# A change to a kernel

A Trainium2 kernel in Tile for eight cores. Each change is traced through the code before it is run; then its result is given, and at the end why.

## The inputs

From the reference program:

~~~python
D_MODEL = 1024
BATCH = 1
SEQ = 256
DEPTH = 1
CHUNK = 64
CONV_DIM = D_MODEL // 2
CONV_WIDTH = 3
ATTN_HEADS = 8
HEAD_DIM = 64
ATTN_DIM = ATTN_HEADS * HEAD_DIM
Q_BLOCK = 128
IN_SPLITS = (CONV_DIM, CONV_DIM, CONV_DIM, ATTN_DIM, ATTN_DIM, ATTN_DIM, ATTN_HEADS, D_MODEL, D_MODEL)
IN_COLS = sum(IN_SPLITS)
N_EXPERTS = 32
TOP_K = 4
D_FF = D_MODEL
SWIGLU_ALPHA = 1.702
SWIGLU_LIMIT = 7.0
ROUTE_BLOCK = 256
RMS_EPS = 1e-5
kernel_name = "hybrid_gated_conv_fox_moe_block"
_drawn_inputs = setup_float32
def setup_float32(seed: int = 0) -> dict:
    key = jax.random.key(0)
    ks = jax.random.split(key, 16)
    f32 = jnp.float32
    nrm = lambda k, shp, s: jax.random.normal(k, shp, f32) * s
    return {
        "x": nrm(ks[0], (BATCH, SEQ, D_MODEL), 1.0),
        "g_mix": 1.0 + nrm(ks[1], (D_MODEL,), 0.02),
        "w_in": nrm(ks[2], (D_MODEL, IN_COLS), D_MODEL ** -0.5),
        "conv_w": nrm(ks[3], (CONV_WIDTH, CONV_DIM), CONV_WIDTH ** -0.5),
        "b_f": 3.0 + nrm(ks[4], (ATTN_HEADS,), 0.5),
        "w_conv_o": nrm(ks[5], (CONV_DIM, D_MODEL), CONV_DIM ** -0.5),
        "w_attn_o": nrm(ks[6], (ATTN_DIM, D_MODEL), ATTN_DIM ** -0.5),
        "w_out": nrm(ks[7], (D_MODEL, D_MODEL), D_MODEL ** -0.5),
        "g_ffn": 1.0 + nrm(ks[8], (D_MODEL,), 0.02),
        "w_router": nrm(ks[9], (D_MODEL, N_EXPERTS), D_MODEL ** -0.5),
        "b_router": nrm(ks[10], (N_EXPERTS,), 0.01),
        "w_gate_up": nrm(ks[11], (N_EXPERTS, D_MODEL, 2 * D_FF), D_MODEL ** -0.5),
        "b_gate_up": nrm(ks[12], (N_EXPERTS, 2 * D_FF), 0.01),
        "w_down": nrm(ks[13], (N_EXPERTS, D_FF, D_MODEL), D_FF ** -0.5),
        "b_down": nrm(ks[14], (N_EXPERTS, D_MODEL), 0.01),
        "g_final": 1.0 + nrm(ks[15], (D_MODEL,), 0.02),
    }
def setup_float32(seed=0):
    import zlib
    import numpy as np
    out = dict(_drawn_inputs(seed))
    spreads = {}
    factors = {'b_gate_up': 8.0, 'b_down': 8.0, 'g_final': 2.861}
    for name, (base, spread) in spreads.items():
        noise = np.random.default_rng([zlib.crc32(name.encode()), seed]).standard_normal(out[name].shape)
        drawn = base * np.exp(spread * noise) if base else spread * noise
        out[name] = __import__('jax').numpy.asarray(drawn.astype(out[name].dtype))
    for name, factor in factors.items():
        out[name] = (out[name] * factor).astype(out[name].dtype)
    return out
def setup_inputs():
    return {k: jnp.asarray(v).astype(jnp.bfloat16) for k, v in setup_float32(0).items()}
~~~

## The kernel

This version passes the check below.

~~~python
import numpy as np
import ml_dtypes
import concourse.bass as bass
import concourse.tile as tile
from concourse import mybir
ALL = ("core_a", "core_b", "hbm")
F32 = mybir.dt.float32
BF = mybir.dt.bfloat16
U32 = mybir.dt.uint32
ALU = mybir.AluOpType
AF = mybir.ActivationFunctionType
AX = mybir.AxisListType
GROUPS = [list(range(8))]
D = 1024
S = 256
NE = 4
CAP = 64
def input_shard_spec():
    return {
        "conv_w": (None, ALL),
        "b_f": (ALL,),
        "w_conv_o": (None, ALL),
        "w_attn_o": (None, ALL),
        "w_out": (None, ALL),
        "w_router": (ALL, None),
        "w_gate_up": (ALL, None, None),
        "b_gate_up": (ALL, None),
        "w_down": (ALL, None, None),
        "b_down": (ALL, None),
    }
def _constants():
    p = np.arange(128)
    ident = np.eye(128, dtype=np.float32)
    mask = np.where(p[None, :] <= p[:, None], 0.0, -1e30)
    k = np.arange(256)
    nu = np.where(p[:, None] <= k[None, :], -1.0, 0.0)
    strict = np.where(p[:, None] < p[None, :], 1.0, 0.0)
    perm = np.zeros((128, 256), np.float32)
    for pp in range(16):
        for t in range(2):
            for q in range(3):
                perm[pp * 6 + t * 3 + q, pp * 8 + t * 4 + q] = 1.0
            perm[pp * 2 + t, 128 + pp * 8 + t * 4 + 3] = 1.0
    iota = np.broadcast_to(np.arange(1.0, CAP + 1), (128, CAP))
    cbf = np.concatenate([ident, mask, nu, strict, perm, iota], axis=1).astype(ml_dtypes.bfloat16)
    blk = np.where(p[:, None] // 4 == p[None, :] // 4, 1.0 / D, 0.0)
    tab = np.zeros((8, 128, 140), np.float32)
    for r in range(8):
        tab[r, :, 0:128] = blk
        tab[r, :, 128:132] = 4 * r + np.arange(4)
        oh = ident[:, 16 * r : 16 * r + 16].astype(ml_dtypes.bfloat16)
        tab[r, :, 132:140] = np.ascontiguousarray(oh).view(np.float32)
    return cbf, tab
def kernel(tc, ins, outs):
    nc = tc.nc
    out = outs[0][:, :, :]
    ins = {k: a[tuple(slice(None) for _ in a.shape)] for k, a in ins.items()}
    v, s, g, pe, sy = nc.vector, nc.scalar, nc.gpsimd, nc.tensor, nc.sync
    cbf_np, tab_np = _constants()
    cbf_d = nc.inline_tensor(cbf_np, name="cbf")
    tab_d = nc.inline_tensor(tab_np, name="tab")
    x = ins["x"][0]
    w_in = ins["w_in"]
    SP = mybir.EngineType.SP
    with (
        tc.sbuf_pool(name="c", bufs=1) as c,
        tc.sbuf_pool(name="w", bufs=27) as wp,
        tc.sbuf_pool(name="t", bufs=2) as tp,
        tc.psum_pool(name="ps", bufs=4) as ps,
    ):
        pid = sy.partition_id()
        pid_g = g.partition_id()
        def t1(shape, dt, name):
            return c.tile(shape, dt, name=name)
        x_sb = t1([128, 2, D], BF, "x_sb")
        cbf = t1([128, 960], BF, "cbf_sb")
        bf_sb = t1([128, 1], BF, "bf_sb")
        vecs = t1([24, 128], BF, "vecs")
        wm = t1([128, 8, 648], BF, "wm")
        woc = t1([128, 8, 128], BF, "woc")
        wo = t1([128, 8, 128], BF, "wo")
        xs = t1([128, 2, 128], BF, "xs")
        wr = t1([128, 32], BF, "wr")
        br = t1([128, 32], BF, "br")
        tab = t1([128, 140], F32, "tab")
        bgu = t1([64, 128], BF, "bgu")
        bd = t1([NE, D], BF, "bd")
        gfin = t1([128, 256], BF, "gfin")
        ones = t1([128, 128], BF, "ones")
        nh = t1([128, 2], F32, "nh")
        up = t1([128, 258], F32, "up")
        sel = t1([128, 1032], BF, "sel")
        v.memset(vecs[:], 0.0)
        s.dma_start(out=vecs[0:8, :], in_=ins["g_mix"].rearrange("(k p) -> k p", p=128))
        s.dma_start(out=vecs[8:16, :], in_=ins["g_ffn"].rearrange("(k p) -> k p", p=128))
        g.dma_start(out=vecs[18:21, 64:128], in_=ins["conv_w"])
        g.dma_start(out=bf_sb[:], in_=ins["b_f"].partition_broadcast(128))
        g.dma_start(out=vecs[16:17, :], in_=ins["g_ffn"].rearrange("(k p) -> k p", p=128)[bass.ds(pid_g, 1), :])
        v.memset(ones[:], 1.0)
        v.memset(nh[:], -0.5)
        v.memset(up[64:128, 0:2], 0.0)
        v.memset(sel[:], 0.0)
        w3 = w_in.rearrange("(k p) n -> p k n", p=128)
        def win(dst, n, src, mult):
            sy.dma_start(out=wm[:, :, dst : dst + n], in_=w3[:, :, bass.ds(pid * mult + src, n)])
        with tc.manual_schedule(engines={SP}):
            sy.dma_start(out=x_sb[:], in_=x.rearrange("(p t) d -> p t d", t=2))
            sy.dma_start(out=cbf[:], in_=cbf_d[:, :])
            win(640, 1, 3072, 1)
            win(576, 64, 2560, 64)
            win(0, 64, 1536, 64)
            win(64, 64, 512, 64)
            win(128, 64, 2048, 64)
            win(192, 64, 1024, 64)
            win(256, 64, 0, 64)
            win(320, 128, 3080, 128)
            win(448, 128, 4104, 128)
            sy.dma_start(out=woc[0:64], in_=ins["w_attn_o"].rearrange("(r p) n -> p r n", p=64))
            sy.dma_start(out=woc[64:128], in_=ins["w_conv_o"].rearrange("(r p) n -> p r n", p=64))
            sy.dma_start(out=wo[:], in_=ins["w_out"].rearrange("(k p) n -> p k n", p=128))
            sy.dma_start(out=wr[:], in_=ins["w_router"])
            hist = []
            def stream(shape, src):
                wt = wp.tile([128, 2048], BF, name="wt")
                n = shape[0] * shape[1]
                dst = wt[:, 0:n].rearrange("p (k n) -> p k n", k=shape[0])
                src = src.rearrange("(k p) n -> p k n", p=128)
                cut = 2 if len(hist) < 36 else 1
                back = 4 if cut == 2 else 3
                w = shape[1] // cut
                for j in range(cut):
                    i = sy.dma_start(out=dst[:, :, j * w : j * w + w], in_=src[:, :, j * w : j * w + w])
                    if len(hist) >= back:
                        tc.add_manual_dep(
                            i.ins,
                            hist[-back].ins.name,
                            mybir.DependencyInfo(mybir.DependencyClass.Sync, mybir.DependencyReason.DATA),
                            reason="few in flight",
                        )
                    hist.append(i)
                return dst
            def load_gu(e):
                gu_t[e] = [stream((1, 2048), ins["w_gate_up"][e, k * 128 : (k + 1) * 128, :])[:, 0, :] for k in range(8)]
            def load_dn(e):
                row = {}
                if e < NE - 1:
                    for j in range(4):
                        d = stream((2, 1024), ins["w_down"][e, j * 256 : (j + 1) * 256, :])
                        for i in range(2):
                            row[2 * j + i] = d[:, i, :]
                else:
                    for c0, c1, parts in ((0, 512, (4, 4)), (512, 768, (8,)), (768, 1024, (4, 2, 2))):
                        k0 = 0
                        for n in parts:
                            d = stream((n, c1 - c0), ins["w_down"][e, k0 * 128 : (k0 + n) * 128, c0:c1])
                            for i in range(n):
                                row[k0 + i, c0] = d[:, i, :]
                            k0 += n
                dn_t[e] = row
            gu_t, dn_t = {}, {}
            load_gu(0)
            for e in range(NE):
                if e + 1 < NE:
                    load_gu(e + 1)
                load_dn(e)
        ident = cbf[:, 0:128]
        mask = cbf[:, 128:256]
        nu = cbf[:, 256:512]
        strict = cbf[:, 512:640]
        perm = cbf[:, 640:896]
        iota = cbf[:, 896:960]
        blk = tab[:, 0:128]
        ids = tab[:, 128:132]
        oh16 = tab[:, 132:140].bitcast(BF)
        def psa(shape, dt=F32):
            return ps.tile(shape, dt, tag="a", name="psa")
        def psb(shape, dt=F32):
            return ps.tile(shape, dt, tag="b", name="psb")
        junk = t1([128, D], BF, "junk")
        junk2 = t1([128, D], BF, "junk2")
        ssq = t1([128, 2], F32, "ssq")
        s.activation(ssq[:], nh[:], AF.Exp)
        s.activation(junk[:], x_sb[:, 0, :], AF.Square, accum_out=ssq[:, 0:1])
        v.tensor_tensor_reduce(junk2[:], x_sb[:, 1, :], x_sb[:, 1, :], 1.0, 0.0, ALU.mult, ALU.add, ssq[:, 1:2])
        rs1 = t1([128, 2], F32, "rs1")
        v.tensor_scalar(rs1[:], ssq[:], 1.0 / D, 1e-5, ALU.mult, ALU.add)
        g.tensor_tensor(rs1[:], rs1[:], nh[:, 0:rs1.shape[1]], ALU.pow)
        g.tensor_copy(xs[:], x_sb[:, :, bass.ds(pid_g * 128, 128)])
        g.dma_start(out=br[:], in_=ins["b_router"].partition_broadcast(128))
        g.dma_start(out=tab[:], in_=tab_d[:, :, :].rearrange("r p e -> p r e")[:, bass.ds(pid_g, 1), :].rearrange("p r e -> p (r e)"))
        g.dma_start(out=bgu[:], in_=ins["b_gate_up"].rearrange("e (m p) -> (e m) p", p=128))
        g.dma_start(out=bd[:], in_=ins["b_down"])
        g.dma_start(
            out=gfin[:],
            in_=ins["g_final"].rearrange("(q c) -> q c", q=4).unsqueeze(0).to_broadcast([32, 4, 256]),
        )
        xn = t1([128, 2, D], BF, "xn")
        for t in range(2):
            v.tensor_scalar(xn[:, t, :], x_sb[:, t, :], rs1[:, t : t + 1], None, ALU.mult)
        vtp = psa([128, 24], BF)
        pe.transpose(vtp[:], vecs[:], ident[0:24, 0:24])
        vT = t1([128, 24], F32, "vT")
        v.tensor_copy(vT[:], vtp[:])
        gmf = vT[:, 0:8]
        gff = vT[:, 8:16]
        gfsf = vT[:, 16:17]
        bff = t1([128, 1], F32, "bff")[:]
        v.tensor_copy(bff, bf_sb[:])
        cwf = vT[:, 18:21]
        hT = t1([128, 8, 256], BF, "hT")
        for k2 in range(2):
            tr = psb([128, 4, 256], BF)
            for kk in range(4):
                for t in range(2):
                    k = k2 * 4 + kk
                    pe.transpose(tr[:, kk, t * 128 : (t + 1) * 128], xn[:, t, k * 128 : (k + 1) * 128], ident)
            for kk in range(4):
                k = k2 * 4 + kk
                ho = hT[:, k, :].rearrange("q (p t) -> q t p", t=2)
                hi = tr[:, kk, :].rearrange("q (t p) -> q t p", t=2)
                if kk % 2 == 0:
                    v.tensor_scalar(ho, hi, gmf[:, k : k + 1], None, ALU.mult)
                else:
                    s.activation(ho, hi, AF.Copy, scale=gmf[:, k : k + 1])
        vf = psb([128, 2, 65])
        for t in range(2):
            for k in range(8):
                pe.matmul(vf[:, t, :], hT[:, k, t * 128 : (t + 1) * 128], wm[:, k, 576:641], start=(k == 0), stop=(k == 7))
        def proj(c0):
            o = psa([128, 256])
            for k in range(8):
                pe.matmul(o[:], wm[:, k, c0 : c0 + 128], hT[:, k, :], start=(k == 0), stop=(k == 7))
            return o
        z = t1([128, 2], F32, "z")
        v.tensor_scalar(z[:], vf[:, :, 64], bff, None, ALU.add)
        az = t1([128, 2], F32, "az")
        v.scalar_tensor_tensor(az[:], z[:], -1.0, z[:], ALU.mult, ALU.max)
        ez = t1([128, 2], F32, "ez")
        s.activation(ez[:], az[:], AF.Exp, scale=-1.0)
        lz = t1([128, 2], F32, "lz")
        s.activation(lz[:], ez[:], AF.Ln, bias=1.0)
        lf = t1([128, 2], F32, "lf")
        v.scalar_tensor_tensor(lf[:], z[:], 0.0, lz[:], ALU.min, ALU.subtract)
        lf4 = t1([128, 4], BF, "lf4")
        v.tensor_copy(lf4[:, 0:2], lf[:])
        v.tensor_tensor(lf4[:, 2:4], lf[:], lf4[:, 0:2], ALU.subtract)
        lfb = t1([128, 4, 128], BF, "lfb")
        v.tensor_copy(lfb[:], lf4[:].unsqueeze(2).to_broadcast([128, 4, 128]))
        vsb = t1([128, 2, 64], BF, "vsb")
        v.tensor_copy(vsb[:], vf[:, :, 0:64])
        qcc = proj(0)
        kcx = proj(128)
        xcb = proj(192)
        qT = t1([64, 256], BF, "qT")
        kT = t1([64, 256], BF, "kT")
        s.activation(qT[:], qcc[0:64, :], AF.Copy, scale=0.125)
        s.activation(kT[:], kcx[0:64, :], AF.Copy)
        ccs = t1([128, 256], F32, "ccs")
        s.activation(ccs[64:128, :], qcc[64:128, :], AF.Copy)
        v.tensor_tensor(up[64:128, 2:258], ccs[64:128, :], kcx[64:128, :], ALU.mult)
        a0 = t1([128, 256], F32, "a0")
        a1 = t1([128, 256], F32, "a1")
        snd1 = t1([128, 256], BF, "snd1")
        v.tensor_scalar(a0[64:128, :], up[64:128, 0:256], cwf[64:128, 0:1], None, ALU.mult)
        v.scalar_tensor_tensor(a1[64:128, :], up[64:128, 1:257], cwf[64:128, 1:2], a0[64:128, :], ALU.mult, ALU.add)
        v.scalar_tensor_tensor(a0[64:128, :], up[64:128, 2:258], cwf[64:128, 2:3], a1[64:128, :], ALU.mult, ALU.add)
        v.tensor_tensor(snd1[64:128, :], a0[64:128, :], xcb[64:128, :], ALU.mult)
        pT0 = psb([128, 2, 128], BF)
        pT1 = psb([128, 128], BF)
        pn = []
        for qt in range(2):
            nk = 128 * (qt + 1)
            sc = psb([128, nk])
            pe.matmul(sc[:], qT[:, qt * 128 : qt * 128 + 128], kT[:, 0:nk], start=True, stop=False)
            for hl in range(2):
                pe.matmul(sc[:], lfb[:, 2 * hl, :], nu[:, 0:nk], start=False, stop=False)
                if qt == 1:
                    pe.matmul(sc[:, 128:256], lfb[:, 2 * hl + 1, :], nu[:, 0:128], start=False, stop=False)
            pe.matmul(sc[:, nk - 128 : nk], ident, mask, start=False, stop=True)
            nm = t1([128, 1], F32, f"nm{qt}")
            v.reduce_max(nm[:], sc[:], axis=AX.X, negate=True)
            pr = t1([128, nk], BF, f"pr{qt}")
            sm = t1([128, 1], F32, f"sm{qt}")
            s.activation(pr[:], sc[:], AF.Exp, bias=nm[:], accum_out=sm[:])
            v.reciprocal(sm[:], sm[:])
            pnq = t1([128, nk], BF, f"pn{qt}")
            v.tensor_scalar(pnq[:], pr[:], sm[:], None, ALU.mult)
            pn.append(pnq)
            pe.transpose(pT0[:, qt, :], pnq[:, 0:128], ident)
            if qt == 1:
                pe.transpose(pT1[:], pnq[:, 128:256], ident)
        pt0 = t1([128, 256], BF, "pt0")
        pt1 = t1([128, 128], BF, "pt1")
        v.tensor_copy(pt0[:], pT0[:].rearrange("p a b -> p (a b)"))
        s.activation(pt1[:], pT1[:], AF.Copy)
        oT = psb([64, 256])
        pe.matmul(oT[:], vsb[:, 0, :], pt0[:], start=True, stop=False)
        pe.matmul(oT[:, 128:256], vsb[:, 1, :], pt1[:], start=False, stop=True)
        v.tensor_copy(snd1[0:64, :], oT[:])
        def gather8(send, recv, pat, mode):
            with tc.collective(replica_groups=GROUPS, shared_outs=[recv], sems=1) as cc:
                (sem,) = cc.sems
                inc = cc.remote_dma_broadcast_einops(recv, send, remote_sem=sem, **{mode: pat})
                cc.wait_inc(sem, inc, acquire=[recv])
        rc1 = t1([128, 8, 256], BF, "rc1")
        gather8(snd1[:], rc1[:], "R p f -> S p R f", "repeat")
        gcp = proj(320)
        gap = proj(448)
        tg = t1([128, 2, 256], F32, "tg")
        s.activation(tg[:, 0, :], gcp[:], AF.Tanh, scale=0.5)
        s.activation(tg[:, 1, :], gap[:], AF.Tanh, scale=0.5)
        v.tensor_scalar(tg[:], tg[:], 0.5, 0.5, ALU.mult, ALU.add)
        yc = psa([128, 256])
        ya = psa([128, 256])
        for r in range(8):
            pe.matmul(ya[:], woc[0:64, r, :], rc1[0:64, r, :], start=(r == 0), stop=(r == 7))
        for r in range(8):
            pe.matmul(yc[:], woc[64:128, r, :], rc1[64:128, r, :], start=(r == 0), stop=(r == 7))
        m0 = t1([128, 256], F32, "m0")
        m1 = t1([128, 256], F32, "m1")
        snd2 = t1([128, 256], BF, "snd2")
        v.tensor_tensor(m1[:], tg[:, 1, :], ya[:], ALU.mult)
        v.tensor_tensor(m0[:], tg[:, 0, :], yc[:], ALU.mult)
        v.tensor_tensor(
            snd2[:].rearrange("q (t p) -> q p t", t=2),
            m0[:].rearrange("q (p t) -> q p t", t=2),
            m1[:].rearrange("q (p t) -> q p t", t=2),
            ALU.add,
        )
        rc2 = t1([128, 8, 256], BF, "rc2")
        gather8(snd2[:], rc2[:], "R p f -> S p R f", "repeat")
        x2T = psa([128, 256])
        for t in range(2):
            pe.matmul(x2T[:, t * 128 : t * 128 + 128], xs[:, t, :], ident, start=(t == 0), stop=False)
        for r in range(8):
            pe.matmul(x2T[:], wo[:, r, :], rc2[:, r, :], start=False, stop=(r == 7))
        x2 = psa([128, 2, 128])
        pe.matmul(x2[:], ident, xs[:], start=True, stop=False)
        for r in range(8):
            for t in range(2):
                pe.matmul(x2[:, t, :], rc2[:, r, t * 128 : t * 128 + 128], wo[:, r, :], start=False, stop=(r == 7 and t == 1))
        xf = t1([128, 256], F32, "xf")
        v.tensor_scalar(xf[:], x2T[:], gfsf, None, ALU.mult)
        xhi = t1([128, 256], BF, "xhi")
        v.tensor_copy(xhi[:], xf[:])
        xlo = t1([128, 256], BF, "xlo")
        v.tensor_tensor(xlo[:], xf[:], xhi[:], ALU.subtract)
        snd3 = t1([128, 194], F32, "snd3")
        snd3b = snd3[:].bitcast(BF)
        lgp = psb([128, 2, 32])
        for t in range(2):
            pe.matmul(lgp[:, t, :], xhi[:, t * 128 : t * 128 + 128], wr[:], start=True, stop=False)
            pe.matmul(lgp[:, t, :], xlo[:, t * 128 : t * 128 + 128], wr[:], start=False, stop=True)
        for t in range(2):
            s.activation(junk[:, 0:128], x2[:, t, :], AF.Square, accum_out=snd3[:, 192 + t : 193 + t])
        s.activation(snd3b[:, 0:256], x2[:].rearrange("p a b -> p (a b)"), AF.Copy)
        v.tensor_copy(snd3[:, 128:192], lgp[:].rearrange("p a b -> p (a b)"))
        rc3 = t1([128, 8, 194], F32, "rc3")
        gather8(snd3[:], rc3[:], "R p f -> S p R f", "repeat")
        xg = rc3[:].rearrange("p r f -> p (r f)").bitcast(BF).rearrange("p (r f) -> p r f", r=8)
        rc2w = rc2[:].rearrange("p r f -> p (r f)")
        warm = psb([128, 512])
        for i in range(18):
            pe.matmul(warm[:] if i < 6 else warm[:].rearrange("p (a b) -> p a b", a=2), ident, rc2w[:, 0:512] if i < 6 else xg[:, 0:2, 0:256], start=True, stop=True)
        lg = t1([128, 66], F32, "lg")
        v.tensor_reduce(lg[:], rc3[:, :, 128:194].rearrange("p r f -> p f r"), AX.X, ALU.add)
        rst = t1([128, 2], F32, "rst")
        v.tensor_scalar(rst[:], lg[:, 64:66], 1.0 / D, 1e-5, ALU.mult, ALU.add)
        g.tensor_tensor(rst[:], rst[:], nh[:, 0:rst.shape[1]], ALU.pow)
        brf = t1([128, 32], F32, "brf")
        v.tensor_copy(brf[:], br[:])
        logit = t1([128, 2, 32], F32, "logit")
        v8 = t1([128, 2, 8], F32, "v8")
        i8 = t1([128, 2, 8], U32, "i8")
        for t in range(2):
            v.scalar_tensor_tensor(logit[:, t, :], lg[:, t * 32 : t * 32 + 32], rst[:, t : t + 1], brf[:], ALU.mult, ALU.add)
            v.max(v8[:, t, :], logit[:, t, :])
            v.max_index(i8[:, t, :], v8[:, t, :], logit[:, t, :])
        i4 = t1([128, 2, 4], F32, "i4")
        v.tensor_copy(i4[:], i8[:, :, 0:4])
        eq = t1([128, 2, NE, 4], F32, "eq")
        for t in range(2):
            v.tensor_tensor(
                eq[:, t],
                i4[:, t, :].unsqueeze(1).to_broadcast([128, NE, 4]),
                ids.unsqueeze(2).to_broadcast([128, NE, 4]),
                ALU.is_equal,
            )
        mk = t1([128, 2, NE], F32, "mk")
        v.tensor_reduce(mk[:], eq[:], AX.X, ALU.add)
        mkb = t1([128, 2, NE], BF, "mkb")
        v.tensor_copy(mkb[:], mk[:])
        pos = psb([128, 2, NE])
        pe.matmul(pos[:, 0, :], strict, mkb[:, 0, :], start=True, stop=True)
        pe.matmul(pos[:, 1, :], ones[:], mkb[:, 0, :], start=True, stop=False)
        pe.matmul(pos[:, 1, :], strict, mkb[:, 1, :], start=False, stop=True)
        posm = t1([128, 2, NE], BF, "posm")
        v.scalar_tensor_tensor(posm[:], pos[:], 1.0, mk[:], ALU.add, ALU.mult)
        hit = t1([128, 2, NE, CAP], BF, "hit")
        og = t1([128, 2, NE, CAP], BF, "og")
        for t in range(2):
            v.tensor_tensor(
                hit[:, t],
                iota.unsqueeze(1).to_broadcast([128, NE, CAP]),
                posm[:, t, :].unsqueeze(2).to_broadcast([128, NE, CAP]),
                ALU.is_equal,
            )
            v.tensor_scalar(og[:, t], hit[:, t], rst[:, t : t + 1], None, ALU.mult)
        xe = hT
        for k2 in range(4):
            gp = psa([128, 2, NE * CAP])
            for kk in range(2):
                k = 2 * k2 + kk
                for t in range(2):
                    pe.matmul(
                        gp[:, kk, :],
                        xg[:, k, t * 128 : t * 128 + 128],
                        og[:, t].rearrange("p e j -> p (e j)"),
                        start=(t == 0),
                        stop=(t == 1),
                    )
            for kk in range(2):
                k = 2 * k2 + kk
                if kk == 0:
                    v.tensor_scalar(xe[:, k, :], gp[:, kk, :], gff[:, k : k + 1], None, ALU.mult)
                else:
                    s.activation(xe[:, k, :], gp[:, kk, :], AF.Copy, scale=gff[:, k : k + 1])
        def gate_up_mm(e, mid=None):
            pg_ = psa([128, 8, CAP])
            pu_ = psa([128, 8, CAP])
            for h, o in ((0, pg_), (1, pu_)):
                pe.matmul(
                    o[:],
                    bgu[:],
                    ident[0:64, e * 16 + h * 8 : e * 16 + h * 8 + 8].unsqueeze(2).to_broadcast([64, 8, CAP]),
                    start=True,
                    stop=False,
                    skip_group_check=True,
                )
            for k in range(8):
                if k == 3 and mid is not None:
                    mid()
                for h, o in ((0, pg_), (1, pu_)):
                    for m in range(8):
                        pe.matmul(
                            o[:, m, :],
                            gu_t[e][k][:, h * 1024 + m * 128 : h * 1024 + m * 128 + 128],
                            xe[:, k, e * CAP : (e + 1) * CAP],
                            start=False,
                            stop=(k == 7 and m == 7),
                            skip_group_check=True,
                        )
            return pg_, pu_
        def swiglu(pre):
            pg_, pu_ = pre
            gg = tp.tile([128, 8, CAP], F32, name="gg")
            th = tp.tile([128, 8, CAP], F32, name="th")
            uu = tp.tile([128, 8, CAP], F32, name="uu")
            act = tp.tile([128, 8, CAP], BF, name="act")
            v.tensor_scalar(gg[:], pg_[:], 7.0, None, ALU.min)
            s.activation(th[:], gg[:], AF.Tanh, scale=0.851)
            v.tensor_scalar(uu[:], pu_[:], 7.0, -7.0, ALU.min, ALU.max)
            v.scalar_tensor_tensor(uu[:], uu[:], 1.0, gg[:], ALU.add, ALU.mult)
            v.scalar_tensor_tensor(act[:], th[:], 1.0, uu[:], ALU.add, ALU.mult)
            return act
        def gate_up(e, mid=None):
            return swiglu(gate_up_mm(e, mid))
        ys = [t1([128, D], BF, f"ys{e2}") for e2 in range(2)]
        def evac(dst, src, n):
            m = n * 7 // 16
            v.tensor_copy(dst[:, 0:m], src[:, 0:m])
            s.activation(dst[:, m:n], src[:, m:n], AF.Copy)
        def rows_of(e):
            return slice((e % 2) * 64, (e % 2) * 64 + 64)
        def down_t(e, act, c0=0, c1=D, mid=None):
            n = (c1 - c0) // 128
            yt = psa([128, n, CAP])
            for k in range(8):
                if k == 5 and mid is not None:
                    mid()
                wk = dn_t[e][k, c0] if e == NE - 1 else dn_t[e][k]
                for m in range(n):
                    pe.matmul(
                        yt[:, m, :],
                        wk[:, m * 128 : m * 128 + 128],
                        act[:, k, :],
                        start=(k == 0 and m == 0),
                        stop=(k == 7 and m == n - 1),
                        skip_group_check=True,
                    )
            ysb = tp.tile([128, 8, CAP], BF, name="ysb")
            evac(ysb[:, 0:n, :].rearrange("p m j -> p (m j)"), yt[:].rearrange("p m j -> p (m j)"), n * CAP)
            return ysb
        def turn(e, ysb, c0=0, c1=D):
            r = rows_of(e)
            yp = psa([128, c1 - c0], BF)
            for m in range((c1 - c0) // 128):
                pe.transpose(yp[r, m * 128 : m * 128 + 128], ysb[:, m, :], ident)
            evac(ys[e // 2][r, c0:c1], yp[r, :], c1 - c0)
        def down_cols(e, act, c0, c1, mid=None):
            r = rows_of(e)
            yp = psa([128, c1 - c0])
            for k in range(8):
                if k == 5 and mid is not None:
                    mid()
                pe.matmul(yp[r, :], act[:, k, :], dn_t[e][k, c0], start=(k == 0), stop=(k == 7))
            evac(ys[e // 2][r, c0:c1], yp[r, :], c1 - c0)
        def comb_piece(c0):
            if c0 == 0:
                return [(t, combA[t][:]) for t in range(2)], 512
            return [(t, (combC if c0 == 512 else combD)[:, t, :]) for t in range(2)], 256
        def combine(e2, c0):
            lst, n = comb_piece(c0)
            for t, dst in lst:
                pe.matmul(
                    dst, sT[:, e2, t, :], ys[e2][:, c0 : c0 + n], start=False, stop=(e2 == 1 and (c0 == 0 or t == 1)), skip_group_check=True
                )
        snd4 = x_sb[:].rearrange("p h (g c) -> p (h g) c", g=4)
        rc4 = [xn[0:96].rearrange("p t (q c) -> p (t q) c", q=4), rc2[0:32]]
        def exchange(i):
            src = snd4[:, 0:6, :] if i == 0 else snd4[:, 6:8, :]
            gather8(src, rc4[i], "R (S p) g c -> S (p g) R c", "rearrange")
        def fold(i):
            n = 96 if i == 0 else 32
            for r in range(8):
                pe.matmul(
                    red[:], perm[0:n, i * 128 : i * 128 + 128], rc4[i][:, r, :], start=False, stop=(i == 1 and r == 7), skip_group_check=True
                )
        v.tensor_copy(
            sel[:].rearrange("p (g x) -> p g x", x=129)[:, :, 0:128:8], oh16.unsqueeze(1).to_broadcast([128, 8, 16])
        )
        with tc.manual_schedule(engines={mybir.EngineType.PE, mybir.EngineType.DVE}):
            pre = gate_up_mm(0)
            nv = t1([128, 2], F32, "nv")
            v.tensor_scalar(nv[:], v8[:, :, 0], -1.0, None, ALU.mult)
            e4 = t1([128, 2, 4], F32, "e4")
            es = t1([128, 2], F32, "es")
            for t in range(2):
                s.activation(e4[:, t, :], v8[:, t, 0:4], AF.Exp, bias=nv[:, t : t + 1], accum_out=es[:, t : t + 1])
            v.reciprocal(es[:], es[:])
            gt = t1([128, 2, NE], F32, "gt")
            gte = t1([128, 2, NE, 4], F32, "gte")
            for t in range(2):
                v.scalar_tensor_tensor(
                    gte[:, t],
                    eq[:, t],
                    es[:, t : t + 1],
                    e4[:, t, :].unsqueeze(1).to_broadcast([128, NE, 4]),
                    ALU.mult,
                    ALU.mult,
                )
            v.tensor_reduce(gt[:], gte[:], AX.X, ALU.add)
            gtb = t1([128, 2, NE], BF, "gtb")
            v.tensor_copy(gtb[:], gt[:])
            gth = t1([128, 2, NE], F32, "gth")
            v.tensor_scalar(gth[:], gt[:], 0.5, None, ALU.mult)
            pg = t1([128, 2, NE, CAP], BF, "pg")
            for t in range(2):
                v.tensor_tensor(pg[:, t], hit[:, t], gth[:, t, :].unsqueeze(2).to_broadcast([128, NE, CAP]), ALU.mult)
            gTp = psb([NE, 2, 128], BF)
            for t in range(2):
                pe.transpose(gTp[:, t, :], gtb[:, t, :], ident)
            gT = t1([NE, 2, 128], BF, "gT")
            s.activation(gT[:], gTp[:], AF.Copy)
            sT = t1([128, 2, 2, 128], BF, "sT")
            sTp = psb([128, 2, 2, 128], BF)
            for e2 in range(2):
                for t in range(2):
                    pe.transpose(sTp[:, e2, t, :], pg[:, t, 2 * e2 : 2 * e2 + 2, :].rearrange("p e j -> p (e j)"), ident)
            s.activation(sT[:], sTp[:], AF.Copy)
            combA = [psb([128, 512]) for t in range(2)]
            combC = psb([128, 2, 256])
            combD = psb([128, 2, 256])
            for c0 in (0, 512, 768):
                lst, n = comb_piece(c0)
                for t, dst in lst:
                    pe.matmul(dst, gT[:, t, :], bd[:, c0 : c0 + n], start=(c0 == 0 or t == 0), stop=False, skip_group_check=True)
            act = {0: swiglu(pre)}
            act[1] = gate_up(1)
            y0 = down_t(0, act[0])
            act[2] = gate_up(2, lambda: turn(0, y0))
            y1 = down_t(1, act[1])
            act[3] = gate_up(3, lambda: turn(1, y1))
            for c0 in (0, 512, 768):
                combine(0, c0)
            red = psa([128, 256])
            for gi in range(8):
                t, q = gi // 4, gi % 4
                pe.matmul(
                    red[:].rearrange("p (r c) -> p r c", r=2),
                    sel[:, gi * 128 : gi * 128 + 128],
                    xg[:, 2 * q : 2 * q + 2, t * 128 : t * 128 + 128],
                    start=(gi == 0),
                    stop=False,
                    skip_group_check=True,
                )
            y2 = down_t(2, act[2])
            turn(2, y2)
            def col0():
                combine(1, 0)
                for t in range(2):
                    evac(snd4[:, 3 * t : 3 * t + 2, :].rearrange("p a b -> p (a b)"), combA[t][:], 512)
            def col2():
                combine(1, 512)
                v.tensor_copy(snd4[:, 2, :], combC[:, 0, :])
                s.activation(snd4[:, 5, :], combC[:, 1, :], AF.Copy)
                exchange(0)
            y3 = down_t(3, act[3], 0, 512)
            y3b = down_t(3, act[3], 512, 768, lambda: turn(3, y3, 0, 512))
            col0()
            turn(3, y3b, 512, 768)
            down_cols(3, act[3], 768, 1024, col2)
            combine(1, 768)
            v.tensor_copy(snd4[:, 6, :], combD[:, 0, :])
            s.activation(snd4[:, 7, :], combD[:, 1, :], AF.Copy)
            exchange(1)
            fold(0)
            fold(1)
        fs = t1([128, 1], F32, "fs")
        s.activation(junk[:, 0:256], red[:], AF.Square, accum_out=fs[:])
        rp = psa([128, 1])
        pe.matmul(rp[:], blk, fs[:], start=True, stop=True)
        rf = t1([128, 1], F32, "rf")
        v.tensor_scalar(rf[:], rp[:], 1e-5, None, ALU.add)
        g.tensor_tensor(rf[:], rf[:], nh[:, 0:rf.shape[1]], ALU.pow)
        snd5 = t1([128, 256], BF, "snd5")
        v.scalar_tensor_tensor(snd5[:], red[:], rf[:], gfin[:], ALU.mult, ALU.mult)
        rc5 = rc1
        gather8(snd5[:], rc5[:], "R p f -> S p R f", "repeat")
        sy.dma_start(out=out[0].rearrange("(s p t) (q c) -> (p t q) s c", t=2, s=8, q=4), in_=rc5[:])
~~~

## The check

Each version is built for the chip and then run in the instruction-level simulator with its race detector on. The run must end, and the outputs must be finite and agree with the reference within bounds. A version can fail by a data race, a semaphore race, a deadlock, NaN or inf, wrong values, a read of memory that it has not written, or a refusal by the build. The simulator fills memory that was never written with NaN and refuses most reads of bytes that still belong to an earlier tile. Tile gives a tile its slot at its first write; tiles of one tag take their slots in the order in which the code first writes them, while other ready work may be reordered; a deadlock over slots is found when the kernel is built.

## Change 1, to the kernel above

~~~diff
--- before.py
+++ after.py
@@ -1,3 +1,4 @@
+from contextlib import ExitStack
 import numpy as np
 import ml_dtypes
 import concourse.bass as bass
@@ -35,11 +36,11 @@
     k = np.arange(256)
     nu = np.where(p[:, None] <= k[None, :], -1.0, 0.0)
     strict = np.where(p[:, None] < p[None, :], 1.0, 0.0)
-    perm = np.zeros((128, 256), np.float32)
+    perm = np.zeros((128, 260), np.float32)
     for pp in range(16):
         for t in range(2):
-            for q in range(3):
-                perm[pp * 6 + t * 3 + q, pp * 8 + t * 4 + q] = 1.0
+            for q in range(2):
+                perm[pp * 4 + t * 2 + q, pp * 8 + t * 4 + q] = 1.0
             perm[pp * 2 + t, 128 + pp * 8 + t * 4 + 3] = 1.0
     iota = np.broadcast_to(np.arange(1.0, CAP + 1), (128, CAP))
     cbf = np.concatenate([ident, mask, nu, strict, perm, iota], axis=1).astype(ml_dtypes.bfloat16)
@@ -68,12 +69,13 @@
         tc.sbuf_pool(name="t", bufs=2) as tp,
         tc.psum_pool(name="ps", bufs=4) as ps,
     ):
+        est = ExitStack()
         pid = sy.partition_id()
         pid_g = g.partition_id()
         def t1(shape, dt, name):
             return c.tile(shape, dt, name=name)
         x_sb = t1([128, 2, D], BF, "x_sb")
-        cbf = t1([128, 960], BF, "cbf_sb")
+        cbf = t1([128, 964], BF, "cbf_sb")
         bf_sb = t1([128, 1], BF, "bf_sb")
         vecs = t1([24, 128], BF, "vecs")
         wm = t1([128, 8, 648], BF, "wm")
@@ -120,13 +122,13 @@
             sy.dma_start(out=wo[:], in_=ins["w_out"].rearrange("(k p) n -> p k n", p=128))
             sy.dma_start(out=wr[:], in_=ins["w_router"])
             hist = []
-            def stream(shape, src):
+            def stream(shape, src, last=False):
                 wt = wp.tile([128, 2048], BF, name="wt")
                 n = shape[0] * shape[1]
                 dst = wt[:, 0:n].rearrange("p (k n) -> p k n", k=shape[0])
                 src = src.rearrange("(k p) n -> p k n", p=128)
                 cut = 2 if len(hist) < 36 else 1
-                back = 4 if cut == 2 else 3
+                back = 4 if cut == 2 else 6 if last else 3
                 w = shape[1] // cut
                 for j in range(cut):
                     i = sy.dma_start(out=dst[:, :, j * w : j * w + w], in_=src[:, :, j * w : j * w + w])
@@ -152,7 +154,7 @@
                     for c0, c1, parts in ((0, 512, (4, 4)), (512, 768, (8,)), (768, 1024, (4, 2, 2))):
                         k0 = 0
                         for n in parts:
-                            d = stream((n, c1 - c0), ins["w_down"][e, k0 * 128 : (k0 + n) * 128, c0:c1])
+                            d = stream((n, c1 - c0), ins["w_down"][e, k0 * 128 : (k0 + n) * 128, c0:c1], True)
                             for i in range(n):
                                 row[k0 + i, c0] = d[:, i, :]
                             k0 += n
@@ -167,8 +169,8 @@
         mask = cbf[:, 128:256]
         nu = cbf[:, 256:512]
         strict = cbf[:, 512:640]
-        perm = cbf[:, 640:896]
-        iota = cbf[:, 896:960]
+        perm = cbf[:, 640:900]
+        iota = cbf[:, 900:964]
         blk = tab[:, 0:128]
         ids = tab[:, 128:132]
         oh16 = tab[:, 132:140].bitcast(BF)
@@ -297,13 +299,14 @@
         pe.matmul(oT[:], vsb[:, 0, :], pt0[:], start=True, stop=False)
         pe.matmul(oT[:, 128:256], vsb[:, 1, :], pt1[:], start=False, stop=True)
         v.tensor_copy(snd1[0:64, :], oT[:])
-        def gather8(send, recv, pat, mode):
-            with tc.collective(replica_groups=GROUPS, shared_outs=[recv], sems=1) as cc:
-                (sem,) = cc.sems
-                inc = cc.remote_dma_broadcast_einops(recv, send, remote_sem=sem, **{mode: pat})
-                cc.wait_inc(sem, inc, acquire=[recv])
+        def send8(cc, i, send, recv, pat, mode):
+            inc = cc.remote_dma_broadcast_einops(recv, send, remote_sem=cc.sems[i], **{mode: pat})
+            cc.wait_inc(cc.sems[i], inc, acquire=[recv])
         rc1 = t1([128, 8, 256], BF, "rc1")
-        gather8(snd1[:], rc1[:], "R p f -> S p R f", "repeat")
+        rc2 = t1([128, 8, 256], BF, "rc2")
+        rc3 = t1([128, 8, 194], F32, "rc3")
+        cc1 = est.enter_context(tc.collective(replica_groups=GROUPS, shared_outs=[rc1[:], rc2[:], rc3[:]], sems=3))
+        send8(cc1, 0, snd1[:], rc1[:], "R p f -> S p R f", "repeat")
         gcp = proj(320)
         gap = proj(448)
         tg = t1([128, 2, 256], F32, "tg")
@@ -327,8 +330,7 @@
             m1[:].rearrange("q (p t) -> q p t", t=2),
             ALU.add,
         )
-        rc2 = t1([128, 8, 256], BF, "rc2")
-        gather8(snd2[:], rc2[:], "R p f -> S p R f", "repeat")
+        send8(cc1, 1, snd2[:], rc2[:], "R p f -> S p R f", "repeat")
         x2T = psa([128, 256])
         for t in range(2):
             pe.matmul(x2T[:, t * 128 : t * 128 + 128], xs[:, t, :], ident, start=(t == 0), stop=False)
@@ -355,8 +357,8 @@
             s.activation(junk[:, 0:128], x2[:, t, :], AF.Square, accum_out=snd3[:, 192 + t : 193 + t])
         s.activation(snd3b[:, 0:256], x2[:].rearrange("p a b -> p (a b)"), AF.Copy)
         v.tensor_copy(snd3[:, 128:192], lgp[:].rearrange("p a b -> p (a b)"))
-        rc3 = t1([128, 8, 194], F32, "rc3")
-        gather8(snd3[:], rc3[:], "R p f -> S p R f", "repeat")
+        send8(cc1, 2, snd3[:], rc3[:], "R p f -> S p R f", "repeat")
+        est.close()
         xg = rc3[:].rearrange("p r f -> p (r f)").bitcast(BF).rearrange("p (r f) -> p r f", r=8)
         rc2w = rc2[:].rearrange("p r f -> p (r f)")
         warm = psb([128, 512])
@@ -501,7 +503,7 @@
             r = rows_of(e)
             yp = psa([128, c1 - c0])
             for k in range(8):
-                if k == 5 and mid is not None:
+                if k == 4 and mid is not None:
                     mid()
                 pe.matmul(yp[r, :], act[:, k, :], dn_t[e][k, c0], start=(k == 0), stop=(k == 7))
             evac(ys[e // 2][r, c0:c1], yp[r, :], c1 - c0)
@@ -516,15 +518,17 @@
                     dst, sT[:, e2, t, :], ys[e2][:, c0 : c0 + n], start=False, stop=(e2 == 1 and (c0 == 0 or t == 1)), skip_group_check=True
                 )
         snd4 = x_sb[:].rearrange("p h (g c) -> p (h g) c", g=4)
-        rc4 = [xn[0:96].rearrange("p t (q c) -> p (t q) c", q=4), rc2[0:32]]
+        cb4 = rc3[:].rearrange("p r f -> p (r f)").bitcast(BF)[:, 0:2048].rearrange("p (r c) -> p r c", r=8)
+        rc4 = [xn[0:64].rearrange("p t (q c) -> p (t q) c", q=4), rc2[0:32], cb4[0:32]]
+        rc5 = rc1
         def exchange(i):
-            src = snd4[:, 0:6, :] if i == 0 else snd4[:, 6:8, :]
-            gather8(src, rc4[i], "R (S p) g c -> S (p g) R c", "rearrange")
+            src = snd4[:, 0:4, :] if i == 0 else snd4[:, 2 * i + 2 : 2 * i + 4, :]
+            send8(cc2, i, src, rc4[i], "R (S p) g c -> S (p g) R c", "rearrange")
         def fold(i):
-            n = 96 if i == 0 else 32
+            r0, n, m0 = ((0, 64, 0), (0, 32, 129), (0, 32, 128))[i]
             for r in range(8):
                 pe.matmul(
-                    red[:], perm[0:n, i * 128 : i * 128 + 128], rc4[i][:, r, :], start=False, stop=(i == 1 and r == 7), skip_group_check=True
+                    red[:], perm[r0 : r0 + n, m0 : m0 + 128], rc4[i][:, r, :], start=False, stop=False, skip_group_check=True
                 )
         v.tensor_copy(
             sel[:].rearrange("p (g x) -> p g x", x=129)[:, :, 0:128:8], oh16.unsqueeze(1).to_broadcast([128, 8, 16])
@@ -594,28 +598,29 @@
                     stop=False,
                     skip_group_check=True,
                 )
+            cc2 = est.enter_context(
+                tc.collective(replica_groups=GROUPS, shared_outs=[*rc4, rc5[0:64], rc5[64:128]], sems=5)
+            )
             y2 = down_t(2, act[2])
-            turn(2, y2)
-            def col0():
-                combine(1, 0)
-                for t in range(2):
-                    evac(snd4[:, 3 * t : 3 * t + 2, :].rearrange("p a b -> p (a b)"), combA[t][:], 512)
-            def col2():
-                combine(1, 512)
-                v.tensor_copy(snd4[:, 2, :], combC[:, 0, :])
-                s.activation(snd4[:, 5, :], combC[:, 1, :], AF.Copy)
-                exchange(0)
-            y3 = down_t(3, act[3], 0, 512)
-            y3b = down_t(3, act[3], 512, 768, lambda: turn(3, y3, 0, 512))
-            col0()
-            turn(3, y3b, 512, 768)
-            down_cols(3, act[3], 768, 1024, col2)
+            y3 = down_t(3, act[3], 0, 512, lambda: turn(2, y2))
+            turn(3, y3, 0, 512)
+            y3b = down_t(3, act[3], 512, 768)
+            combine(1, 0)
+            for t in range(2):
+                evac(snd4[:, 2 * t : 2 * t + 2, :].rearrange("p a b -> p (a b)"), combA[t][:], 512)
+            exchange(0)
+            def last_piece(i, bank):
+                v.tensor_copy(snd4[:, 2 * i + 2, :], bank[:, 0, :])
+                s.activation(snd4[:, 2 * i + 3, :], bank[:, 1, :], AF.Copy)
+                exchange(i)
+            down_cols(3, act[3], 768, 1024, lambda: turn(3, y3b, 512, 768))
+            combine(1, 512)
+            last_piece(1, combC)
             combine(1, 768)
-            v.tensor_copy(snd4[:, 6, :], combD[:, 0, :])
-            s.activation(snd4[:, 7, :], combD[:, 1, :], AF.Copy)
-            exchange(1)
+            last_piece(2, combD)
             fold(0)
             fold(1)
+            fold(2)
         fs = t1([128, 1], F32, "fs")
         s.activation(junk[:, 0:256], red[:], AF.Square, accum_out=fs[:])
         rp = psa([128, 1])
@@ -625,6 +630,11 @@
         g.tensor_tensor(rf[:], rf[:], nh[:, 0:rf.shape[1]], ALU.pow)
         snd5 = t1([128, 256], BF, "snd5")
         v.scalar_tensor_tensor(snd5[:], red[:], rf[:], gfin[:], ALU.mult, ALU.mult)
-        rc5 = rc1
-        gather8(snd5[:], rc5[:], "R p f -> S p R f", "repeat")
-        sy.dma_start(out=out[0].rearrange("(s p t) (q c) -> (p t q) s c", t=2, s=8, q=4), in_=rc5[:])
+        ov = out[0].rearrange("(s p t) (q c) -> (p t q) s c", t=2, s=8, q=4)
+        for i, eng in enumerate((sy, s)):
+            half = slice(i * 64, i * 64 + 64)
+            send8(cc2, 3 + i, snd5[half], rc5[half], "R p f -> S p R f", "repeat")
+        est.close()
+        for i, eng in enumerate((sy, s)):
+            half = slice(i * 64, i * 64 + 64)
+            eng.dma_start(out=ov[half], in_=rc5[half])
~~~

### Trace

1. The hunks in order.
   - `perm` widens to 260 columns. Its first block is keyed by rows `pp * 4 + t * 2 + q`, q in 0..1. `cbf` becomes 964 wide and the `perm`/`iota` slices shift.
   - `est = ExitStack()` is added.
   - `stream` gains `last`, which makes `back` 6 for the final expert's down weights.
   - `gather8` becomes `send8`. `cc1` covers `rc1`, `rc2`, `rc3` with 3 semaphores.
   - `down_cols` runs `mid` at k == 4.
   - `rc4` gets three buffers: `xn[0:64]`, `rc2[0:32]` and `cb4[0:32]` over `rc3`. `fold` uses windows of `perm` and never sets `stop`.
   - `cc2` opens after the `sel` matmuls with 5 semaphores. The tail of expert 3 is reordered, with three exchanges.
   - The final gather is split into partition halves, and the output goes by SP and ACT.

2. Constants. The concatenation is 128+128+256+128+260+64 = 964, which matches the tile. `perm` is 640:900 and `iota` 900:964. `fold(0)` uses rows 0:64 and columns 0:128: row pp*4+t*2+q goes to column pp*8+t*4+q, with pp=15, t=1, q=1 giving row 63 to column 125. `fold(1)` reads columns 129:257, so the one at 128+pp*8+t*4+3 lands at local column pp*8+t*4+2, which is q=2. `fold(2)` reads 128:256 and lands at q=3. The last nonzero column is 255, and 257 is below 260. Does the first block leak into these windows? Its columns end at 125, so no. The three folds cover q = 0,1, then 2, then 3.

3. Exchange layouts. `combA[t]` holds 512 columns, q=0 and q=1, copied to `snd4[:, 2 * t : 2 * t + 2, :]`, so g = t*2+q. With p=16 per core, "(p g)" gives 64 rows pp*4+t*2+q, matching the first block. `last_piece(1)` writes `snd4` 4 and 5 and `exchange(1)` sends 4:6. `last_piece(2)` writes 6 and 7 and sends 6:8. Rows are pp*2+t, 32 in number. Sources are disjoint, so a later copy does not touch a send in flight. `xn[0:64]` as "p (t q) c" is [64, 8, 256]. `cb4` takes 2048 of 8*194*2 = 3104 bf16 elements, giving [32, 8, 256]. All match "S (p g) R c".

4. Are the receive buffers free when peers write? `xg` is `rc3`; its last readers are the gather matmuls and the eight `sel` matmuls into `red`. `cc2` is entered after that loop and names all of `rc4` and both halves of `rc5` in `shared_outs`. `rc2` is last read by `x2`, `x2T` and the `warm` matmuls, `xn` by the early transposes, and `rc1` by `ya`/`yc`, all earlier. The earlier version also declared reused buffers (`xn`, `rc2`, `rc1`) this way and relied on entry to announce them. The line `shared_outs=[*rc4, rc5[0:64], rc5[64:128]]` closes it, since Tile tracks accesses before that point.

5. Semaphores. Each `send8` uses `cc.sems[i]`: 0, 1, 2 in `cc1`; 0, 1, 2 and then 3, 4 in `cc2`. Can a fast peer's increment for phase 1 satisfy phase 0's wait? Each phase has its own semaphore, so no. In `cc1` the three outputs have no earlier reader, so one opening handshake suffices. Each core issues a send before its wait, and `snd2` depends on `rc1` from everybody, so progress follows the same order on all cores. No cycle appears.

6. ExitStack. `est.close()` runs `cc1`'s exit, and the stack may be entered again. `cc2` is entered inside `manual_schedule` and closed after it, so the contexts do not nest strictly. Whether the builder objects is not printed; this stays a residual doubt. Ordinary instructions inside an open collective read `rc1` and `rc2` only after `wait_inc(..., acquire=[recv])`.

7. PSUM tag "a", four slots. `red` lives to the end, leaving three. First writes then go yt2, yt3, turn(2), turn(3,y3), yt3b, down_cols, turn(3,y3b), rp. At turn(2), `red`, yt2, yt3 and turn2 fill the four slots at most. turn(3,y3) needs yt2, whose evacuation depends on nothing later. turn(3,y3b) opens inside `down_cols` with `red` and the open bank held; yt3b and the previous turn have evacuations queued earlier on DVE. DVE's order is evac y2, turn2, y3, turn3, y3b, combA, turn3b, down_cols, combC, which follows PE's order. No slot cycle.

8. Pool "t", `ysb`, two slots: y3 needs y1's slot, freed by turn(1) in `gate_up(3)`. y3b needs y2's, freed by turn(2) inside y3's loop. Both come earlier in PE order.

9. Data for `combine`. `combine(1, 0)` reads `ys[1][:, 0:512]` after turn(2) (rows 0:64) and turn(3, y3) (rows 64:128). `combine(1, 512)` follows the `mid` of `down_cols`, which fills rows 64:128 of 512:768. `combine(1, 768)` follows the evacuation of `down_cols`. Everything is written first. The DVE and ACT reads of one `combC` bank are serialized by Tile's bank tracking.

10. `stop=False` on every `fold`. Does the read of `red` break? The Trainium skill's PSUM page says `last_mm` behaves as 0x0 with no observable effect, and the first `sel` matmul sets `start`. The folds carry `skip_group_check=True`. The passing `gate_up_mm` reads regions m = 0..6 that never had `stop`, though its bank did get one. A simulator check on open groups remains unprinted.

11. Streams. 32+12+6 = 50 tiles; the first 18 are cut in two, giving 36 entries. Expert 3's tiles come after that, so `hist[-6]` exists. Completion waits on data still come from Tile; more in flight changes only timing.

12. Final halves. `snd5[half]` and `rc5[half]` are [64, 256] and [64, 8, 256] at partitions 0 and 64. In `ov`, strides q=256, t=1024, p=2048 merge into one dim, so `ov[half]` is a plain slice. `s.dma_start` is a plain copy, allowed on ACT by the DMA page. The data of `cbf` grows by 8 bytes per partition.

13. Weighing. Layouts, semaphores, slots and handshake all close. The riskiest new access is the peers' writes to `cb4` over `xg`, closed by opening `cc2` after the last `sel` matmul with `cb4` in `shared_outs`. What remains is unprinted builder behaviour over open collectives and the missing `stop`. The forecast is a pass.

Verdict before the run: it passes the check (chance of passing: 77 in 100).

### Result

The version passed the check.

## Why change 1 passed

A near version failed with a data race:

~~~text
concourse.bass_interp.WorkerRaceCondition: Worker process crashed during simulation: 1 (exit code 1), 2 (exit code 1), 3 (exit code 1), 4 (exit code 1), 5 (exit code 1), 6 (exit code 1), 7 (exit code 1), 8 (exit code 1)
Worker 1 raised bass_rust.RaceCondition: Multi-core race on rc3_443: prior op issued by core 0, current op issued by core 1 (detected on core 0)
WRITE(rc3_443) without proper synchronization with prior op READ(rc3_443) which is core 0 PE instruction #1710, but this WRITE is only synchronized with core 0 PE instructions through #334.
[cut]
~~~

From that version to this one:

~~~diff
--- before.py
+++ after.py
@@ -522,7 +522,4 @@
         rc4 = [xn[0:64].rearrange("p t (q c) -> p (t q) c", q=4), rc2[0:32], cb4[0:32]]
         rc5 = rc1
-        cc2 = est.enter_context(
-            tc.collective(replica_groups=GROUPS, shared_outs=[*rc4, rc5[0:64], rc5[64:128]], sems=5)
-        )
         def exchange(i):
             src = snd4[:, 0:4, :] if i == 0 else snd4[:, 2 * i + 2 : 2 * i + 4, :]
@@ -602,4 +599,7 @@
                     skip_group_check=True,
                 )
+            cc2 = est.enter_context(
+                tc.collective(replica_groups=GROUPS, shared_outs=[*rc4, rc5[0:64], rc5[64:128]], sems=5)
+            )
             y2 = down_t(2, act[2])
             y3 = down_t(3, act[3], 0, 512, lambda: turn(2, y2))
~~~

The easiest place to break was the third landing buffer. `cb4` is the first 2048 bf16 columns of `rc3`, and `xg` is a view of the same `rc3`. On the PE, `xg` is read by `warm`, by the `gp` gather and last by the eight `red` matmuls, whose operand is `xg[:, 2 * q : 2 * q + 2, t * 128 : t * 128 + 128]`. In `exchange(2)` every peer pushes into partitions 0:32 of those columns.

What keeps it right is the place of `cc2 = est.enter_context(tc.collective(... shared_outs=[*rc4, ...], sems=5))`, after that loop: the readiness given to peers covers reads of the shared buffers traced before entry.

The near version opened the same collective before `def exchange(i)`, ahead of the `red` loop. Its message names a READ of `rc3_443` by core 0 PE instruction #1710 and core 1's WRITE, synchronized with core 0's PE only through #334. The message does not print that instruction, but the eight `red` matmuls are the only PE reads of `rc3` traced between the two positions, so the read is one of them. The rule comes from the message with the two differing hunks.

`rc2`, `xn` and `rc1` have their last earlier readers ahead of both positions.

On a chip. No chip run of this version is shown, and a pass in the simulator leaves that open.

The trace in hindsight. The forecast was right. Step 4 decided it: last `xg` reader, then entry with all of `rc4` in `shared_outs`.

Step 5 holds: `rc1`, `rc2` and `rc3` are new tiles when `cc1` opens. Step 7 holds; it leaves out that expert 3's two `psa` banks from `gate_up` precede `red`, but `swiglu` frees them. Step 11 holds: `parts` gives 2+1+3 = 6 tiles, so 50 is correct.

The result settles the doubts in steps 6 and 10, which rested on unprinted behaviour of the builder and the simulator.

To carry over. When a collective's landing buffer aliases a tile still being read, check that the collective is entered after the last local read of those bytes, not merely that the send comes after it.
